# A change to a kernel

A Trainium2 kernel in raw Bass. Each change is traced through the code before it is run; then its result is given, and at the end why.

## The inputs

From the reference program:

~~~python
D_MODEL = 1024
BATCH = 1
SEQ = 256
DEPTH = 2
DEC_BATCH = 1
DEC_SEQ = 512
PAST_LEN = 128
GRID_W = 64
HEAD_DIM = 64
AXIAL_DIM = HEAD_DIM // 2
GQA_HEADS = 8
GQA_KV_HEADS = 2
GQA_GROUP = GQA_HEADS // GQA_KV_HEADS
DIFF_HEADS = 4
DIFF_V_DIM = 2 * HEAD_DIM
GQA_Q = GQA_HEADS * HEAD_DIM
GQA_KV = GQA_KV_HEADS * HEAD_DIM
DIFF_QK = DIFF_HEADS * 2 * HEAD_DIM
DIFF_V = DIFF_HEADS * DIFF_V_DIM
MIX_WIDTH = GQA_Q + DIFF_V
IN_WIDTH = GQA_Q + 2 * GQA_KV + 2 * DIFF_QK + DIFF_V
SPLITS = (GQA_Q, GQA_Q + GQA_KV, GQA_Q + 2 * GQA_KV, GQA_Q + 2 * GQA_KV + DIFF_QK, GQA_Q + 2 * GQA_KV + 2 * DIFF_QK)
D_FF = ((8 * D_MODEL + 3 * 256 - 1) // (3 * 256)) * 256
ROPE_THETA = 10000.0
Q_BLOCK = 128
NORM_EPS = 1e-6
DIFF_NORM_EPS = 1e-5
kernel_name = "hybrid_gqa_axial_diffattn_encoder"
_drawn_inputs = setup_inputs
def setup_inputs(seed: int = 0) -> dict:
    key = jax.random.key(seed)
    ks = jax.random.split(key, 18)
    f32 = jnp.float32
    def gain(k, shape):
        return 1.0 + 0.02 * jax.random.normal(k, shape, f32)
    return {
        "x_prompt": jax.random.normal(ks[0], (BATCH, SEQ, D_MODEL), f32),
        "x_sample": jax.random.normal(ks[1], (DEC_BATCH, DEC_SEQ, D_MODEL), f32),
        "w_in": jax.random.normal(ks[2], (DEPTH, D_MODEL, IN_WIDTH), f32) * D_MODEL ** -0.5,
        "w_out": jax.random.normal(ks[3], (DEPTH, MIX_WIDTH, D_MODEL), f32) * MIX_WIDTH ** -0.5,
        "attn_norm": gain(ks[4], (DEPTH, D_MODEL)),
        "gqa_q_norm": gain(ks[5], (DEPTH, HEAD_DIM)),
        "gqa_k_norm": gain(ks[6], (DEPTH, HEAD_DIM)),
        "diff_lambda_q1": 0.1 * jax.random.normal(ks[7], (DEPTH, HEAD_DIM), f32),
        "diff_lambda_k1": 0.1 * jax.random.normal(ks[8], (DEPTH, HEAD_DIM), f32),
        "diff_lambda_q2": 0.1 * jax.random.normal(ks[9], (DEPTH, HEAD_DIM), f32),
        "diff_lambda_k2": 0.1 * jax.random.normal(ks[10], (DEPTH, HEAD_DIM), f32),
        "diff_sub_norm": gain(ks[11], (DEPTH, DIFF_V_DIM)),
        "ffn_norm": gain(ks[12], (DEPTH, D_MODEL)),
        "w_gate_up": jax.random.normal(ks[13], (DEPTH, D_MODEL, 2 * D_FF), f32) * D_MODEL ** -0.5,
        "w_down": jax.random.normal(ks[14], (DEPTH, D_FF, D_MODEL), f32) * D_FF ** -0.5,
        "final_norm": gain(ks[15], (D_MODEL,)),
    }
def setup_inputs(seed=0):
    import zlib
    import numpy as np
    out = dict(_drawn_inputs(seed))
    spreads = {}
    factors = {'gqa_q_norm': 8.0,
     'gqa_k_norm': 8.0,
     'diff_lambda_q2': 4.136,
     'diff_sub_norm': 3.656,
     'ffn_norm': 3.2,
     'final_norm': 2.842}
    for name, (base, spread) in spreads.items():
        noise = np.random.default_rng([zlib.crc32(name.encode()), seed]).standard_normal(out[name].shape)
        drawn = base * np.exp(spread * noise) if base else spread * noise
        out[name] = __import__('jax').numpy.asarray(drawn.astype(out[name].dtype))
    for name, factor in factors.items():
        out[name] = (out[name] * factor).astype(out[name].dtype)
    return out
~~~

## The kernel

This version passes the check below. Parts that the changes do not touch are left out, as marked.

~~~python
import concourse.bass as bass
from concourse import mybir
from contextlib import ExitStack
# ... lines 4 to 9 stand in the diff
P = 128
D = 1024
KT = D // P
T_PROMPT, T_SAMPLE = 2, 4
T = T_PROMPT + T_SAMPLE
TOK = T * P
HALF_TOK = TOK // 2
L = 2
HD = 64
GQA_Q, GQA_KV, DIFF_QK, DIFF_V = 512, 128, 512, 512
FF = 2816
FT = FF // P
EPS, SUB_EPS = 1e-6, 1e-5
# ... lines 23 to 38 stand in the diff
          diff_sub_norm, gains, w_gate_up, w_down, ident_c, rope_c, laminit_c, y_prompt, y_sample):
    ctx = ExitStack()
    with ctx:
        def sb(name, shape, dt=F32, where=ctx):
            return where.enter_context(nc.sbuf_tensor(name, shape, dt))
        class Signal:
            def __init__(self, name, per, credit=0):
                self.sem = ctx.enter_context(nc.semaphore(name))
                self.per, self.credit = per, credit
            def at(self, l, k):
                return l * self.per + (self.credit + 1 + k)
# ... lines 50 to 54 left out
        w_lo = [sb(f"w_lo{s}", [P, 1024], F32R) for s in range(SPLIT)]
# ... lines 56 to 62 stand in the diff
        rope_g = sb("rope_g", [P, 4, 4, HD])
        qk_gain = sb("qk_gain", [P, 2, L, HD])
        lam_in = stage[:, 5, :].rearrange("p (i l d) -> p i l d", i=4, l=L)
        lam_prod = stage[:, 4, 0:2 * L * HD].rearrange("p (s l d) -> p s l d", s=2, l=L)
# ... lines 67 to 75 stand in the diff
        ss = sb("ss", [P, 1])
# ... lines 77 to 83 left out
        sub_eps = sb("sub_eps", [P, 1])
# ... lines 85 to 98 stand in the diff
            k_lo = sb("k_lo", [P, TOK], F32R, attn)
            mix = sb("mix", [P, T, P], F32, attn)
        with ExitStack() as ffn:
# ... lines 102 to 107 stand in the diff
        BANK_PT, BANK_O, BANK_M = 4, 6, 7
# ... lines 109 to 115 left out
        setup = Signal("setup", 0)
        half_set = Signal("half_set", 0)
# ... lines 118 to 128 left out
        headsq_done = Signal("headsq_done", 2 * T)
        hss_done = Signal("hss_done", 2 * T)
# ... lines 131 to 134 left out
        rope_t_done = Signal("rope_t_done", 4 * T)
# ... lines 136 to 159 stand in the diff
        out_done = Signal("out_done", 2 * T)
        gate_done = Signal("gate_done", FT)
        up_done = Signal("up_done", FT)
# ... lines 163 to 170 left out
        for g, (_, _, k, _) in enumerate(PROJ):
# ... lines 172 to 192 left out
        def spread(ap, axis, n):
            shape = list(ap.shape)
            return ap.unsqueeze(axis).broadcast_to(shape[:axis] + [n] + shape[axis:])
        def one(ap):
# ... lines 197 to 202 stand in the diff
        wdn = w_down.rearrange("l (k p) c -> l p k c", p=P)
        @block.sync
        def _(sp):
# ... lines 206 to 245 left out
        def _(pool):
# ... lines 247 to 252 left out
            for i, src in enumerate((gqa_q_norm, gqa_k_norm)):
                pool.dma_start(qk_gain[:, i, :, :].rearrange("p l d -> p (l d)"),
                               row(src.rearrange("l d -> (l d)"))).then_inc(const_loaded.sem, 16)
            for i, src in enumerate((lq1, lk1, lq2, lk2)):
                pool.dma_start(lam_in[:, i, :, :].rearrange("p l d -> p (l d)"),
                               row(src.rearrange("l d -> (l d)"))).then_inc(const_loaded.sem, 16)
            pool.dma_start(sub_all[:, :, :].rearrange("p l d -> p (l d)"),
# ... lines 260 to 266 stand in the diff
                pool.wait_ge(sums_ready.sem, sums_ready.at(l, e))
# ... lines 268 to 270 left out
            def norm(l, m):
                for t in range(T):
# ... lines 273 to 279 stand in the diff
                pool.dma_start(gain[:, :], row(gains[at(l * 2 + 1), :].rearrange("o c -> (o c)"))).then_inc(gain_loaded.sem, 16)
                for g in range(2):
                    heads = PROJ[g][3]
# ... lines 283 to 298 left out
        def _(act):
            def high(l, n0, turn, used, event):
                act.wait_ge(w_loaded[n0 % RAW].sem, (l * (CHUNKS // RAW) + (turn + 1)) * 16)
                act.wait_ge(used.sem, used.at(l, event))
                act.activation(w_hi[n0 % SPLIT][:, :], w_raw[n0 % RAW][:, :], ACT.Copy).then_inc(w_hi_done.sem, 1)
# ... lines 304 to 321 left out
            def copy_qkT(l, g, t):
# ... lines 323 to 325 left out
                act.activation(qkT[:, b0:b0 + nb, t * P:(t + 1) * P],
                               bank[:, BANK_T + t % 2, 0:nb * P].rearrange("p (k q) -> p k q", q=P),
                               ACT.Copy).then_inc(qkT_done.sem, 1)
            def read_projection(l, g, t, heads):
                e = g * T + t
# ... lines 331 to 384 stand in the diff
                norm(l, 0)
                n = 0
                for g, (c0, cols, k, heads) in enumerate(PROJ):
                    for kk in range(0, KT, k):
# ... lines 389 to 392 left out
                        for t in range(T):
                            if t == 3 and last:
                                high_at(l, n + 2)
                            if last:
                                read_projection(l, g, t, heads)
                        if not last:
# ... lines 399 to 410 stand in the diff
                norm(l, 1)
                f0 = 0
                for q, F in enumerate(FF_GROUPS):
                    nb = FFN_BASE[q]
                    with act.Fori(0, F // 2) as i:
                        for j in range(2):
                            e = i * 2 + (f0 + j)
                            act.wait_ge(gate_done.sem, gate_done.at(l, e))
                            act.wait_ge(actT_lo_done.sem, actT_lo_done.at(l, e - 2))
# ... lines 420 to 431 stand in the diff
                    f0 += F
            for t in range(T):
                act.wait_ge(x_added.sem, x_added.at(L, -T + t))
                act.wait_ge(ms_done.sem, ms_done.at(L, t - 1))
# ... lines 436 to 438 left out
        def _(dve):
# ... lines 440 to 443 left out
            def norm(l, m):
                dve.wait_ge(gain_loaded.sem, (l * 2 + (m + 1)) * 16)
                for t in range(T + 1):
                    if t < T:
# ... lines 448 to 451 left out
                        dve.scalar_tensor_tensor(h_row[:, t % 3, :], x[:, t, :], rstd[:, :], gain[:, :], ALU.mult,
                                                 ALU.mult).then_inc(h_ready.sem, 1)
                    if t:
                        for b in range(2):
                            e = 2 * (m * T + t - 1) + b
                            dve.wait_ge(hT_hi_done.sem, hT_hi_done.at(l, e))
# ... lines 458 to 464 stand in the diff
                dve.wait_ge(proj_done.sem, proj_done.at(l, e))
                if g < 2:
                    dve.wait_ge(headsq_done.sem, headsq_done.at(l, e))
                    dve.tensor_reduce(hss[:, 0:heads], headsq[:, 0:W].rearrange("p (h d) -> p h d", d=HD), AX.X,
# ... lines 469 to 475 stand in the diff
                                      bank[:, t, 0:W].rearrange("p (h d) -> p h d", d=HD),
                                      spread(hrstd[:, 0:heads], 2, HD), ALU.mult).then_inc(xn_done.sem, 1)
# ... lines 478 to 506 left out
                else:
                    dve.tensor_tensor(stage[:, t, :], xn[:, :], rope_t[:, :], ALU.add).then_inc(rot_ready.sem, 1)
            def row_max(l, e, t):
                S = seq_of(t)[1]
                b = t % 2
# ... lines 512 to 571 stand in the diff
            def add_to_x(l, e, done, ed, t, c):
                dve.wait_ge(done.sem, done.at(l, ed))
                xs = x[:, t, c * COLS:(c + 1) * COLS]
                dve.tensor_tensor(xs, xs, bank[:, t, :], ALU.add).then_inc(x_added.sem, 1)
# ... lines 576 to 585 stand in the diff
            dve.wait_ge(x_loaded.sem, 16 * T)
            dve.sem_inc(x_added.sem, T)
            dve.wait_ge(const_loaded.sem, 16 * 10)
            pairs = lam_in[:, :, :, :].rearrange("p (s a) l d -> p s a (l d)", a=2)
            dve.tensor_tensor(lam_prod[:, :, :, :].rearrange("p s l d -> p s (l d)"), pairs[:, :, 0, :], pairs[:, :, 1, :],
                              ALU.mult).then_inc(setup.sem, 1)
            dve.wait_ge(setup.sem, 1)
            dve.tensor_reduce(lam_sum[:, :, :], lam_prod[:, :, :, :], AX.X, ALU.add).then_inc(setup.sem, 1)
# ... lines 594 to 603 stand in the diff
                    g = one(qk_gain[:, i, at(l), :])
                    dve.tensor_tensor(rope_g[:, 2 * i, :, :], rope[:, 2, :, :], spread(g, 1, 4), ALU.mult)
# ... lines 606 to 616 left out
# ... lines 617 to 635 stand in the diff
# ... lines 636 to 676 left out
        def _(pe):
# ... lines 678 to 695 left out
            def rows_product(l, t, n0, k, kt0, cols, srcT, first, last):
                hi, lo = chunk(n0, k)
                a_hi, a_lo = srcT
                for kk in range(k):
# ... lines 700 to 769 stand in the diff
            with pe.Fori(0, L) as l:
                n = 0
                transpose_rows(l, 0, 0)
                for g, (c0, cols, k, heads) in enumerate(PROJ):
                    for kk in range(0, KT, k):
                        pe.wait_ge(w_lo_done.sem, w_lo_done.at(l, n))
                        for t in range(T):
# ... lines 777 to 787 left out
                            if kk == 0 and g:
# ... lines 789 to 792 left out
                                for b in range(N_BLOCKS[g - 1]):
                                    last = pe.transpose(bank[:, BANK_T + t % 2, b * P:(b + 1) * P],
# ... lines 795 to 805 stand in the diff
# ... lines 806 to 858 left out
def _shape_constants():
# ... lines 860 to 870 left out
    tables = np.stack([np.concatenate([tc, tc], 1), np.concatenate([-ts, ts], 1),
# ... lines 872 to 878 stand in the diff
# ... lines 879 to 894 left out
~~~

## The check

Each version is built for the chip and then run in the instruction-level simulator with its race detector on. The run must end, and the outputs must be finite and agree with the reference within bounds. A version can fail by a data race, a semaphore race, a deadlock, NaN or inf, wrong values, a read of memory that it has not written, or a refusal by the build. The simulator fills memory that was never written with NaN and refuses most reads of bytes that still belong to an earlier tile.

## Change 1, to the kernel above

~~~diff
--- before.py
+++ after.py
@@ -4,6 +4,7 @@
 F32 = mybir.dt.float32
 F32R = mybir.dt.float32r
 BF16 = mybir.dt.bfloat16
+F16 = mybir.dt.float16
 ALU = mybir.AluOpType
 ACT = mybir.ActivationFunctionType
 AX = mybir.AxisListType
@@ -23,16 +24,17 @@
 PAIRS = 8
 COLS = 512
 PROJ = [(0, 512, 2, 8), (512, 256, 4, 2), (768, 512, 2, 8), (1280, 512, 2, 8), (1792, 512, 2, 0)]
-FIRST_BLOCK = [0, 4, 6, 10]
+FIRST_BLOCK = [0, 8, 4, 10]
 N_BLOCKS = [4, 2, 4, 4]
 FF_GROUPS = [8, 8, 6]
 CHUNKS_IN = sum(KT // k for _, _, k, _ in PROJ)
 CHUNKS_OUT = 2 * KT // 2
 FFN_BASE = [CHUNKS_IN + CHUNKS_OUT + sum(3 * f for f in FF_GROUPS[:q]) for q in range(3)]
 CHUNKS = CHUNKS_IN + CHUNKS_OUT + 3 * FT
-RAW = 4
+RAW = 2
 SPLIT = 2
 assert CHUNKS % RAW == 0
+P_SCALE = 2.0 ** 14
 def seq_of(t):
     return (0, T_PROMPT * P, t) if t < T_PROMPT else (T_PROMPT * P, T_SAMPLE * P, t - T_PROMPT)
 def build(nc, x_prompt, x_sample, w_in, w_out, gqa_q_norm, gqa_k_norm, lq1, lk1, lq2, lk2,
@@ -56,7 +58,7 @@
         stage = sb("stage", [P, T, COLS])
         h_row = stage[:, :, :].rearrange("p (s a) c -> p s (a c)", a=2)
         prob = stage[:, 0:4, :].rearrange("p (b h) c -> p b h c", h=2)
-        probT = stage[:, 4:6, :].rearrange("p h (k q) -> p h k q", q=P)
+        probT = stage[:, 4:6, :].bitcast(F16).rearrange("p h (s k q) -> p h s k q", s=2, q=P)
         gain = sb("gain", [P, D])
         ident = sb("ident", [P, P])
         rope = sb("rope", [P, 4, 4, HD])
@@ -67,9 +69,9 @@
         lam_sum = sb("lam_sum", [P, 2, L])
         lam_exp = sb("lam_exp", [P, 2, L])
         lam_dif = sb("lam_dif", [P, L])
-        neg_lam = sb("neg_lam", [P, L])
+        lam_w = sb("lam_w", [P, 3, L])
         laminit = sb("laminit", [P, 2, L])
-        neg_lam_l = sb("neg_lam_l", [P, 1])
+        map_w = sb("map_w", [P, 2])
         sub_all = sb("sub_all", [P, L, P])
         sub_gain = sb("sub_gain", [P, P])
         headsq = sb("headsq", [P, COLS])
@@ -85,14 +87,14 @@
         neg_max = sb("neg_max", [P, 2, 2])
         row_sum = sb("row_sum", [P, 2, 2])
         inv_sum = sb("inv_sum", [P, 3, 2])
-        neg_w2 = sb("neg_w2", [P, 1])
+        row_w = sb("row_w", [P, 2])
         oss = sb("oss", [P, 1])
         oms = sb("oms", [P, 1])
         orstd = sb("orstd", [P, 1])
         xn = sb("xn", [P, COLS])
         with ExitStack() as attn:
             qkT = sb("qkT", [P, 14, TOK], F32, attn)
-            v = sb("v", [P, T, 640], F32, attn)
+            v = [sb(f"v{i}", [P, T, 640], BF16, attn) for i in range(3)]
             q_hi = sb("q_hi", [P, TOK], F32R, attn)
             q_lo = sb("q_lo", [P, TOK], F32R, attn)
             k_hi = sb("k_hi", [P, TOK], F32R, attn)
@@ -102,6 +104,7 @@
             actT_hi = sb("actT_hi", [P, max(FF_GROUPS), TOK], F32R, ffn)
             actT_lo = sb("actT_lo", [P, max(FF_GROUPS), TOK], F32R, ffn)
             silu = sb("silu", [P, 2, 2, HALF_TOK], F32, ffn)
+        v_rest_gqa = headsq[:, COLS - P:COLS]
         rope_t = mix[:, 0:4, :].rearrange("p a b -> p (a b)")
         bank = ctx.enter_context(nc.psum_tensor("bank", [P, 8, 512], F32))
         BANK_T = 6
@@ -136,24 +139,27 @@
         rot_ready = Signal("rot_ready", 4 * T)
         rot_tr = Signal("rot_tr", 4 * T)
         qkT_done = Signal("qkT_done", 4 * T)
-        v_done = Signal("v_done", 2 * T)
-        qk_hi_done = Signal("qk_hi_done", PAIRS)
-        qk_split = Signal("qk_split", PAIRS)
+        v0_done = Signal("v0_done", 2 * T)
+        v_rest = Signal("v_rest", 2 * T)
+        v1_done = Signal("v1_done", 2 * T)
+        v2_done = Signal("v2_done", 2 * T)
+        qk_hi_done = Signal("qk_hi_done", 2 * PAIRS)
+        qk_split = Signal("qk_split", 2 * PAIRS)
         scores_done = Signal("scores_done", PAIRS * T)
         max_done = Signal("max_done", PAIRS * T)
-        exp_done = Signal("exp_done", PAIRS * T, credit=2)
+        exp_done = Signal("exp_done", PAIRS * T)
         inv_done = Signal("inv_done", PAIRS * T)
-        w2_done = Signal("w2_done", 4 * T)
+        row_w_done = Signal("row_w_done", 4 * T)
         p2_done = Signal("p2_done", 4 * T)
         p_comb = Signal("p_comb", 4 * T)
-        pT_tr = Signal("pT_tr", PAIRS * T, credit=2)
-        pT_act = Signal("pT_act", PAIRS * T)
-        pT_dve = Signal("pT_dve", 4 * T)
+        pT_tr = [Signal("pT_tr0", PAIRS * T), Signal("pT_tr1", 4 * T)]
+        pT_hi = [Signal("pT_hi0", PAIRS * T), Signal("pT_hi1", 4 * T)]
+        pT_lo = [Signal("pT_lo0", PAIRS * T), Signal("pT_lo1", 4 * T)]
         o_done = Signal("o_done", PAIRS * T, credit=1)
         oss_done = Signal("oss_done", 4 * T)
         oms_done = Signal("oms_done", 4 * T)
         orstd_done = Signal("orstd_done", 4 * T)
-        mix_ready = Signal("mix_ready", PAIRS * T, credit=1)
+        mix_ready = Signal("mix_ready", PAIRS * T, credit=3)
         mix_tr = Signal("mix_tr", 2 * PAIRS)
         mixT_hi_done = Signal("mixT_hi_done", 2 * PAIRS)
         mixT_lo_done = Signal("mixT_lo_done", 2 * PAIRS, credit=1)
@@ -197,6 +203,7 @@
             return ap.rearrange("p o c -> p (o c)")
         def at(i, n=1):
             return bass.ds(i, n)
+        PARTS = (slice(0, T_PROMPT * P), slice(T_PROMPT * P, TOK))
         win = w_in.rearrange("l (k p) c -> l p k c", p=P)
         wout = w_out.rearrange("l (k p) c -> l p k c", p=P)
         wgu = w_gate_up.rearrange("l (k p) c -> l p k c", p=P)
@@ -260,7 +267,6 @@
                            row(diff_sub_norm.rearrange("l d -> (l d)"))).then_inc(const_loaded.sem, 16)
             pool.memset(neg_half[:, :], -0.5).then_inc(half_set.sem, 1)
             pool.memset(eps_col[:, :], EPS).then_inc(half_set.sem, 1)
-            pool.memset(sub_eps[:, :], 2 * SUB_EPS).then_inc(half_set.sem, 1)
             def inverse_rms(l, e, sums, sums_ready, mean, mean_ready, out, out_ready, eps, used, used_event):
                 if used is not None:
                     pool.wait_ge(used.sem, used.at(l, used_event))
@@ -273,7 +279,7 @@
                     e = m * T + t
                     inverse_rms(l, e, ss[:, :], ss_done, ms[:, :], ms_done, rstd[:, :], rstd_done, eps_col[:, 0:1],
                                 h_ready if e else None, e - 1)
-            pool.wait_ge(half_set.sem, 3)
+            pool.wait_ge(half_set.sem, 2)
             with pool.Fori(0, L) as l:
                 norm(l, 0)
                 pool.wait_ge(h_ready.sem, h_ready.at(l, T - 1))
@@ -331,54 +337,79 @@
                 if g == 2 or g == 3:
                     return
                 act.wait_ge(proj_done.sem, proj_done.at(l, e))
-                if g == 4:
-                    act.activation(v[:, t, P:P + DIFF_V], bank[:, t, :], ACT.Copy).then_inc(v_done.sem, 1)
-                    return
                 if g == 1:
-                    act.activation(v[:, t, 0:P], bank[:, t, P:2 * P], ACT.Copy).then_inc(v_done.sem, 1)
-                if e:
-                    act.wait_ge(hss_done.sem, hss_done.at(l, e - 1))
-                act.activation(headsq[:, 0:heads * HD], bank[:, t, 0:heads * HD],
-                               ACT.Square, scale=HD ** -0.5).then_inc(headsq_done.sem, 1)
-            def exps(l, e, t):
+                    act.activation(v[0][:, t, 0:P], bank[:, t, P:2 * P], ACT.Copy).then_inc(v0_done.sem, 1)
+                elif g == 4:
+                    act.activation(v[0][:, t, P:P + DIFF_V], bank[:, t, :], ACT.Copy).then_inc(v0_done.sem, 1)
+                if g < 2:
+                    if e:
+                        act.wait_ge(hss_done.sem, hss_done.at(l, e - 1))
+                    act.activation(headsq[:, 0:heads * HD], bank[:, t, 0:heads * HD],
+                                   ACT.Square, scale=HD ** -0.5).then_inc(headsq_done.sem, 1)
+                if g in (1, 4):
+                    e = t if g == 1 else T + t
+                    act.wait_ge(v_rest.sem, v_rest.at(l, e))
+                    out, rest = (v[1][:, t, 0:P], v_rest_gqa) if g == 1 else (v[1][:, t, P:P + DIFF_V], headsq[:, :])
+                    act.activation(out, rest, ACT.Copy).then_inc(v1_done.sem, 1)
+            def exps(l, e, t, last_use):
                 S = seq_of(t)[1]
                 b = t % 2
                 act.wait_ge(max_done.sem, max_done.at(l, e))
-                act.wait_ge(pT_tr.sem, pT_tr.at(l, e - 2))
+                if last_use is not None:
+                    act.wait_ge(last_use.sem, last_use.at(l, e - 2))
                 act.activation(prob[:, b, 0, 0:S], bank[:, 2 * b, 0:S], ACT.Exp, bias=neg_max[:, b, 0:1],
                                accum_out=row_sum[:, b, 0:1])
                 act.activation(prob[:, b, 1, 0:S], bank[:, 2 * b + 1, 0:S], ACT.Exp, bias=neg_max[:, b, 1:2],
                                accum_out=row_sum[:, b, 1:2]).then_inc(exp_done.sem, 1)
-            def mixT_high(l, p, e, part):
+            def split_high(l, p, part, qb, kb):
+                cols = PARTS[part]
+                act.activation(q_hi[:, cols], one(qkT[:, at(qb), cols]), ACT.Copy, scale=HD ** -0.5)
+                act.activation(k_hi[:, cols], one(qkT[:, at(kb), cols]), ACT.Copy).then_inc(qk_hi_done.sem, 1)
+            def mixT_high(l, p, part):
                 t0, n = (0, 2) if part == 0 else (2, 4)
-                act.wait_ge(mix_tr.sem, mix_tr.at(l, 2 * e + part))
+                act.wait_ge(mix_tr.sem, mix_tr.at(l, p * 2 + part))
                 act.activation(one(hT_hi[:, at(p), t0 * P:(t0 + n) * P]), bank[:, BANK_M, 0:n * P],
                                ACT.Copy).then_inc(mixT_hi_done.sem, 1)
-            def pair(l, p, e0, gqa, qb, kb):
-                act.activation(q_hi[:, :], one(qkT[:, at(qb), :]), ACT.Copy, scale=HD ** -0.5)
-                act.activation(k_hi[:, :], one(qkT[:, at(kb), :]), ACT.Copy).then_inc(qk_hi_done.sem, 1)
-                exps(l, e0, 0)
-                exps(l, e0 + 1, 1)
+            def probT_high(l, e, t, h, b):
+                nk = seq_of(t)[1] // P
+                act.wait_ge(pT_tr[h].sem, pT_tr[h].at(l, e))
+                act.activation(probT[:, b, 0, 0:nk, :],
+                               bank[:, BANK_PT + b, 0:nk * P].rearrange("p (k q) -> p k q", q=P), ACT.Copy,
+                               scale=P_SCALE).then_inc(pT_hi[h].sem, 1)
+            def pair(l, p, gqa, following):
+                e0 = p * T
+                last_use = pT_tr[1 if gqa else 0]
                 for t in range(T + 1):
-                    if t < T:
-                        nk = seq_of(t)[1] // P
-                        act.wait_ge(pT_tr.sem, pT_tr.at(l, e0 + t))
-                        act.wait_ge(o_done.sem, o_done.at(l, e0 + t - 1))
-                        if gqa:
-                            src, dst = bank[:, BANK_PT, 0:nk * P], probT[:, 0, 0:nk, :]
-                        else:
-                            src, dst = bank[:, BANK_PT + t % 2, 0:nk * P], probT[:, t % 2, 0:nk, :]
-                        act.activation(dst, src.rearrange("p (k q) -> p k q", q=P), ACT.Copy).then_inc(pT_act.sem, 1)
+                    if not gqa and t < T:
+                        for u in ((0, 1) if t == 0 else (t + 1,) if t + 1 < T else ()):
+                            S = seq_of(u)[1]
+                            act.wait_ge(row_w_done.sem, row_w_done.at(l, e0 + (u - 4 * T)))
+                            act.activation(prob[:, u % 2, 1, 0:S], prob[:, u % 2, 1, 0:S], ACT.Copy,
+                                           scale=row_w[:, 1:2]).then_inc(p2_done.sem, 1)
                     if not gqa and t:
-                        act.wait_ge(o_done.sem, o_done.at(l, e0 + t - 1))
-                        act.wait_ge(mix_ready.sem, mix_ready.at(l, e0 + t - 2))
-                        act.activation(headsq[:, 0:P], bank[:, BANK_O, 0:P], ACT.Square, scale=1 / 8,
+                        act.wait_ge(o_done.sem, o_done.at(l, e0 + (t - 1)))
+                        act.wait_ge(mix_ready.sem, mix_ready.at(l, e0 + (t - 2)))
+                        act.activation(headsq[:, 0:P], bank[:, BANK_O, 0:P], ACT.Square, scale=1 / 8 / P_SCALE,
                                        accum_out=oss[:, :]).then_inc(oss_done.sem, 1)
+                    if gqa and t < T:
+                        act.wait_ge(o_done.sem, o_done.at(l, e0 + (t - 1)))
+                        probT_high(l, e0 + t, t, 0, 0)
+                        probT_high(l, e0 + t, t, 1, 1)
                     if t + 2 < T:
-                        exps(l, e0 + t + 2, t + 2)
+                        exps(l, e0 + (t + 2), t + 2, last_use)
+                    elif t < T and following:
+                        exps(l, e0 + (t + 2), t + 2 - T, last_use)
+                    if not gqa and t < T:
+                        act.wait_ge(o_done.sem, o_done.at(l, e0 + (t - 2)))
+                        probT_high(l, e0 + t, t, 0, t % 2)
+                    if following and t == 2:
+                        split_high(l, p + 1, 0, *following)
+                    if following and t == 4:
+                        act.wait_ge(scores_done.sem, scores_done.at(l, e0 + (T - 1)))
+                        split_high(l, p + 1, 1, *following)
                     if t == 3:
-                        mixT_high(l, p, p, 0)
-                mixT_high(l, p, p, 1)
+                        mixT_high(l, p, 0)
+                mixT_high(l, p, 1)
             with act.Fori(0, L) as l:
                 high_at(l, 0)
                 high_at(l, 1)
@@ -399,12 +430,16 @@
                             high_at(l, n + 2)
                         n += 1
                 act.wait_ge(qkT_done.sem, qkT_done.at(l, 4 * T - 1))
+                split_high(l, 0, 0, 0, 8)
+                split_high(l, 0, 1, 0, 8)
+                exps(l, 0, 0, None)
+                exps(l, 1, 1, None)
                 with act.Fori(0, 2) as kv:
                     with act.Fori(0, 2) as r:
-                        p = kv * 2 + r
-                        pair(l, p, kv * (2 * T) + r * T, True, p, kv + 4)
-                with act.Fori(0, 4) as h:
-                    pair(l, h + 4, h * T + 4 * T, False, h + 6, h + 10)
+                        pair(l, kv * 2 + r, True, (kv * 2 + r + 1, kv + r + 8))
+                with act.Fori(4, 7) as p:
+                    pair(l, p, False, (p + 1, p + 7))
+                pair(l, 7, False, None)
                 for _ in range(CHUNKS_OUT):
                     high_at(l, n + 2)
                     n += 1
@@ -420,12 +455,12 @@
                             act.activation(silu[:, j, :, :], bank[:, 4 * j:4 * j + 2, 0:HALF_TOK],
                                            ACT.Silu).then_inc(silu_done.sem, 1)
                             m = nb + 2 * j + 2
-                            high(l, m, i + m // RAW, gate_done, e)
+                            high(l, m, i * (4 // RAW) + m // RAW, gate_done, e)
                             act.wait_ge(act_ready.sem, act_ready.at(l, e))
                             act.activation(one(actT_hi[:, at(i * 2 + j), :]),
                                            silu[:, j, :, :].rearrange("p a b -> p (a b)"),
                                            ACT.Copy).then_inc(actT_hi_done.sem, 1)
-                            high(l, m + 1, i + (m + 1) // RAW, up_done, e)
+                            high(l, m + 1, i * (4 // RAW) + (m + 1) // RAW, up_done, e)
                     for m in range(nb + 2 * F, nb + 3 * F):
                         if m + 2 < CHUNKS:
                             high_at(l, m + 2)
@@ -458,7 +493,17 @@
                             dst = (slice(None), slice(4 * b, 4 * b + 4), slice((t - 1) * P, t * P))
                             dve.tensor_tensor(hT_lo[dst], bank[:, BANK_T + b, :].rearrange("p (k q) -> p k q", q=P),
                                               hT_hi[dst].bitcast(F32), ALU.subtract).then_inc(hT_lo_done.sem, 1)
+            def value_parts(l, e, t, cols, src, rest):
+                dve.wait_ge(v0_done.sem, v0_done.at(l, e))
+                if e:
+                    dve.wait_ge(v2_done.sem, v2_done.at(l, e - 1))
+                dve.tensor_tensor(rest, src, v[0][:, t, cols], ALU.subtract).then_inc(v_rest.sem, 1)
+                dve.wait_ge(v1_done.sem, v1_done.at(l, e))
+                dve.tensor_tensor(v[2][:, t, cols], rest, v[1][:, t, cols], ALU.subtract).then_inc(v2_done.sem, 1)
             def rotate(l, g, t, heads):
+                if g == 4:
+                    value_parts(l, T + t, t, slice(P, P + DIFF_V), bank[:, t, :], headsq[:, :])
+                    return
                 e = g * T + t
                 pos = seq_of(t)[2]
                 W = heads * HD
@@ -469,7 +514,7 @@
                                       ALU.add).then_inc(hss_done.sem, 1)
                     dve.wait_ge(hrstd_done.sem, hrstd_done.at(l, e))
                     if g == 1:
-                        dve.wait_ge(v_done.sem, v_done.at(l, t))
+                        value_parts(l, t, t, slice(0, P), bank[:, t, P:2 * P], v_rest_gqa)
                     if e:
                         dve.wait_ge(rot_ready.sem, rot_ready.at(l, e - 1))
                     dve.tensor_tensor(xn[:, 0:W].rearrange("p (h d) -> p h d", d=HD),
@@ -512,60 +557,79 @@
                 dve.wait_ge(scores_done.sem, scores_done.at(l, e))
                 dve.tensor_reduce(neg_max[:, b, :], bank[:, 2 * b:2 * b + 2, 0:S], AX.X, ALU.max,
                                   negate=True).then_inc(max_done.sem, 1)
-            def combine(l, e, ed, t, gqa):
+            def inverse_sums(l, e, t, gqa):
+                dve.wait_ge(exp_done.sem, exp_done.at(l, e))
+                dve.wait_ge(mix_ready.sem, mix_ready.at(l, e - 3))
+                dve.reciprocal(inv_sum[:, t % 3, :], row_sum[:, t % 2, :]).then_inc(inv_done.sem, 1)
+                if not gqa:
+                    dve.wait_ge(inv_done.sem, inv_done.at(l, e))
+                    dve.tensor_tensor(row_w[:, :], inv_sum[:, t % 3, :], map_w[:, :], ALU.mult).then_inc(row_w_done.sem, 1)
+            def combine(l, e, t):
                 S = seq_of(t)[1]
                 b = t % 2
-                dve.wait_ge(exp_done.sem, exp_done.at(l, e))
-                dve.reciprocal(inv_sum[:, t % 3, :], row_sum[:, b, :]).then_inc(inv_done.sem, 1)
-                if gqa:
-                    return
-                dve.wait_ge(inv_done.sem, inv_done.at(l, e))
-                dve.tensor_tensor(neg_w2[:, :], inv_sum[:, t % 3, 1:2], neg_lam_l[:, :], ALU.mult).then_inc(w2_done.sem, 1)
-                dve.wait_ge(w2_done.sem, w2_done.at(l, ed))
-                dve.tensor_scalar(prob[:, b, 1, 0:S], prob[:, b, 1, 0:S], neg_w2[:, :], None,
-                                  ALU.mult).then_inc(p2_done.sem, 1)
-                dve.wait_ge(p2_done.sem, p2_done.at(l, ed))
-                dve.scalar_tensor_tensor(prob[:, b, 0, 0:S], prob[:, b, 0, 0:S], inv_sum[:, t % 3, 0:1],
+                dve.wait_ge(p2_done.sem, p2_done.at(l, e - 4 * T))
+                dve.scalar_tensor_tensor(prob[:, b, 0, 0:S], prob[:, b, 0, 0:S], row_w[:, 0:1],
                                          prob[:, b, 1, 0:S], ALU.mult, ALU.add).then_inc(p_comb.sem, 1)
+            def probT_low(l, e, t, h, b):
+                nk = seq_of(t)[1] // P
+                dve.wait_ge(pT_hi[h].sem, pT_hi[h].at(l, e))
+                dve.scalar_tensor_tensor(probT[:, b, 1, 0:nk, :],
+                                         bank[:, BANK_PT + b, 0:nk * P].rearrange("p (k q) -> p k q", q=P), P_SCALE,
+                                         probT[:, b, 0, 0:nk, :], ALU.mult, ALU.subtract).then_inc(pT_lo[h].sem, 1)
+            def split_low(l, p, part, qb, kb):
+                cols = PARTS[part]
+                dve.wait_ge(qk_hi_done.sem, qk_hi_done.at(l, p * 2 + part))
+                dve.scalar_tensor_tensor(q_lo[:, cols], one(qkT[:, at(qb), cols]), HD ** -0.5,
+                                         q_hi[:, cols].bitcast(F32), ALU.mult, ALU.subtract)
+                dve.tensor_tensor(k_lo[:, cols], one(qkT[:, at(kb), cols]), k_hi[:, cols].bitcast(F32),
+                                  ALU.subtract).then_inc(qk_split.sem, 1)
             def mixT_low(l, p, part):
                 t0, n = (0, 2) if part == 0 else (2, 4)
-                dve.wait_ge(mixT_hi_done.sem, mixT_hi_done.at(l, 2 * p + part))
+                dve.wait_ge(mixT_hi_done.sem, mixT_hi_done.at(l, p * 2 + part))
                 dve.tensor_tensor(one(hT_lo[:, at(p), t0 * P:(t0 + n) * P]), bank[:, BANK_M, 0:n * P],
                                   one(hT_hi[:, at(p), t0 * P:(t0 + n) * P]).bitcast(F32),
                                   ALU.subtract).then_inc(mixT_lo_done.sem, 1)
-            def pair(l, p, e0, ed0, gqa, qb, kb):
-                dve.wait_ge(qk_hi_done.sem, qk_hi_done.at(l, p))
-                dve.scalar_tensor_tensor(q_lo[:, :], one(qkT[:, at(qb), :]), HD ** -0.5, q_hi[:, :].bitcast(F32),
-                                         ALU.mult, ALU.subtract)
-                dve.tensor_tensor(k_lo[:, :], one(qkT[:, at(kb), :]), k_hi[:, :].bitcast(F32),
-                                  ALU.subtract).then_inc(qk_split.sem, 1)
-                row_max(l, e0, 0)
-                row_max(l, e0 + 1, 1)
-                combine(l, e0, ed0, 0, gqa)
+            def take_product(l, e, u, gqa):
+                if gqa:
+                    dve.wait_ge(o_done.sem, o_done.at(l, e))
+                    dve.scalar_tensor_tensor(mix[:, u, :].rearrange("p (h d) -> p h d", d=HD),
+                                             bank[:, BANK_O, 0:P].rearrange("p (h d) -> p h d", d=HD), 1 / P_SCALE,
+                                             spread(inv_sum[:, u % 3, :], 2, HD), ALU.mult,
+                                             ALU.mult).then_inc(mix_ready.sem, 1)
+                else:
+                    dve.wait_ge(orstd_done.sem, orstd_done.at(l, e - 4 * T))
+                    dve.scalar_tensor_tensor(mix[:, u, :], bank[:, BANK_O, 0:P], orstd[:, :], sub_gain[:, :],
+                                             ALU.mult, ALU.mult).then_inc(mix_ready.sem, 1)
+            def pair(l, p, gqa, following):
+                e0 = p * T
                 for t in range(T + 1):
+                    if t == 0:
+                        inverse_sums(l, e0, 0, gqa)
+                        if not gqa:
+                            combine(l, e0, 0)
                     if t + 1 < T:
-                        combine(l, e0 + t + 1, ed0 + t + 1, t + 1, gqa)
-                    if gqa and t < T:
-                        nk = seq_of(t)[1] // P
-                        dve.wait_ge(pT_tr.sem, pT_tr.at(l, e0 + t))
-                        dve.wait_ge(o_done.sem, o_done.at(l, e0 + t - 1))
-                        dve.tensor_copy(probT[:, 1, 0:nk, :], bank[:, BANK_PT + 1, 0:nk * P].rearrange(
-                            "p (k q) -> p k q", q=P)).then_inc(pT_dve.sem, 1)
-                    if t:
-                        u = t - 1
-                        e = e0 + u
-                        if gqa:
-                            dve.wait_ge(o_done.sem, o_done.at(l, e))
-                            dve.wait_ge(inv_done.sem, inv_done.at(l, e))
-                            dve.tensor_tensor(mix[:, u, :].rearrange("p (h d) -> p h d", d=HD),
-                                              bank[:, BANK_O, 0:P].rearrange("p (h d) -> p h d", d=HD),
-                                              spread(inv_sum[:, u % 3, :], 2, HD), ALU.mult).then_inc(mix_ready.sem, 1)
-                        else:
-                            dve.wait_ge(orstd_done.sem, orstd_done.at(l, ed0 + u))
-                            dve.scalar_tensor_tensor(mix[:, u, :], bank[:, BANK_O, 0:P], orstd[:, :], sub_gain[:, :],
-                                                     ALU.mult, ALU.mult).then_inc(mix_ready.sem, 1)
+                        inverse_sums(l, e0 + (t + 1), t + 1, gqa)
                     if t + 2 < T:
-                        row_max(l, e0 + t + 2, t + 2)
+                        row_max(l, e0 + (t + 2), t + 2)
+                    elif t < T and following:
+                        row_max(l, e0 + (t + 2), t + 2 - T)
+                    if gqa:
+                        if t:
+                            take_product(l, e0 + (t - 1), t - 1, gqa)
+                        if t < T:
+                            probT_low(l, e0 + t, t, 0, 0)
+                            probT_low(l, e0 + t, t, 1, 1)
+                    else:
+                        if t + 1 < T:
+                            combine(l, e0 + (t + 1), t + 1)
+                        if t < T:
+                            probT_low(l, e0 + t, t, 0, t % 2)
+                        if t:
+                            take_product(l, e0 + (t - 1), t - 1, gqa)
+                    if following and t == 2:
+                        split_low(l, p + 1, 0, *following)
+                    if following and t == 4:
+                        split_low(l, p + 1, 1, *following)
                     if t == 3:
                         mixT_low(l, p, 0)
                 mixT_low(l, p, 1)
@@ -576,10 +640,8 @@
             dve.sem_inc(w_lo_done.sem, RAW)
             dve.sem_inc(w_used.sem, 1)
             dve.sem_inc(down_done.sem, 1)
-            dve.sem_inc(exp_done.sem, 2)
-            dve.sem_inc(pT_tr.sem, 2)
             dve.sem_inc(o_done.sem, 1)
-            dve.sem_inc(mix_ready.sem, 1)
+            dve.sem_inc(mix_ready.sem, 3)
             dve.sem_inc(mixT_lo_done.sem, 1)
             dve.sem_inc(act_ready.sem, 2)
             dve.sem_inc(actT_lo_done.sem, 2)
@@ -594,10 +656,20 @@
             dve.wait_ge(lam_exp_done.sem, 1)
             dve.tensor_tensor(lam_dif[:, :], lam_exp[:, 1, :], lam_exp[:, 0, :], ALU.subtract).then_inc(setup.sem, 1)
             dve.wait_ge(setup.sem, 3)
-            dve.tensor_tensor(neg_lam[:, :], lam_dif[:, :], laminit[:, 0, :], ALU.subtract).then_inc(setup.sem, 1)
+            dve.tensor_tensor(lam_dif[:, :], lam_dif[:, :], laminit[:, 0, :], ALU.subtract).then_inc(setup.sem, 1)
             dve.wait_ge(setup.sem, 4)
+            dve.tensor_scalar(lam_w[:, 0, :], lam_dif[:, :], -1.0, 1.0, ALU.mult, ALU.max).then_inc(setup.sem, 1)
+            dve.wait_ge(setup.sem, 5)
+            dve.tensor_tensor(lam_w[:, 0, :], lam_w[:, 0, :], lam_dif[:, :], ALU.max).then_inc(setup.sem, 1)
+            dve.wait_ge(setup.sem, 6)
+            dve.reciprocal(lam_w[:, 1, :], lam_w[:, 0, :]).then_inc(setup.sem, 1)
+            dve.wait_ge(setup.sem, 7)
+            dve.tensor_tensor(lam_w[:, 2, :], lam_w[:, 1, :], lam_dif[:, :], ALU.mult).then_inc(setup.sem, 1)
+            dve.tensor_tensor(lam_w[:, 0, :], lam_w[:, 1, :], lam_w[:, 1, :], ALU.mult).then_inc(setup.sem, 1)
+            dve.wait_ge(setup.sem, 9)
             with dve.Fori(0, L) as l:
-                dve.tensor_copy(neg_lam_l[:, :], neg_lam[:, at(l)])
+                dve.tensor_copy(map_w[:, :], lam_w[:, 1:3, at(l)].rearrange("p s l -> p (s l)"))
+                dve.tensor_scalar(sub_eps[:, :], lam_w[:, 0, at(l)], 2 * SUB_EPS, None, ALU.mult)
                 dve.tensor_tensor(sub_gain[:, :], one(sub_all[:, at(l), :]), laminit[:, 1, at(l)].broadcast_to([P, P]),
                                   ALU.mult)
                 for i in range(2):
@@ -617,19 +689,23 @@
                 n = 0
                 for g, (c0, cols, k, heads) in enumerate(PROJ):
                     for kk in range(0, KT, k):
-                        last = kk == KT - k and g < 4
+                        last = kk == KT - k
                         for t in range(3 if last else 0):
                             rotate(l, g, t, heads)
                         low(l, n + 2, n + 2)
                         for t in range(3 if last else T, T):
                             rotate(l, g, t, heads)
                         n += 1
+                split_low(l, 0, 0, 0, 8)
+                split_low(l, 0, 1, 0, 8)
+                row_max(l, 0, 0)
+                row_max(l, 1, 1)
                 with dve.Fori(0, 2) as kv:
                     with dve.Fori(0, 2) as r:
-                        p = kv * 2 + r
-                        pair(l, p, kv * (2 * T) + r * T, 0, True, p, kv + 4)
-                with dve.Fori(0, 4) as h:
-                    pair(l, h + 4, h * T + 4 * T, h * T, False, h + 6, h + 10)
+                        pair(l, kv * 2 + r, True, (kv * 2 + r + 1, kv + r + 8))
+                with dve.Fori(4, 7) as p:
+                    pair(l, p, False, (p + 1, p + 7))
+                pair(l, 7, False, None)
                 for c in range(2):
                     for kk in range(0, KT, 2):
                         if kk == KT - 2:
@@ -700,70 +776,70 @@
                     i = mm3(bank[:, t, 0:cols], a_hi[:, kt0 + kk, t * P:(t + 1) * P], a_lo[:, kt0 + kk, t * P:(t + 1) * P],
                             hi[:, kk, :], lo[:, kk, :], first and kk == 0, last and kk == k - 1)
                 return i
-            def scores(l, e, t, p):
+            def scores(l, e, t, split, banks_used):
                 k0, S, _ = seq_of(t)
                 b = t % 2
-                pe.wait_ge(exp_done.sem, exp_done.at(l, e - 2))
+                if split is not None:
+                    pe.wait_ge(qk_split.sem, qk_split.at(l, split))
+                if banks_used:
+                    pe.wait_ge(exp_done.sem, exp_done.at(l, e - 2))
                 for h in range(2):
                     rows = slice(h * HD, (h + 1) * HD)
                     i = mm3(bank[:, 2 * b + h, 0:S], q_hi[rows, t * P:(t + 1) * P], q_lo[rows, t * P:(t + 1) * P],
                             k_hi[rows, k0:k0 + S], k_lo[rows, k0:k0 + S], True, True)
                 i.then_inc(scores_done.sem, 1)
-            def transpose_mix(l, p, e0, part):
+            def transpose_mix(l, p, part):
                 t0, n = (0, 2) if part == 0 else (2, 4)
-                pe.wait_ge(mix_ready.sem, mix_ready.at(l, e0 + t0 + n - 1))
-                pe.wait_ge(mixT_lo_done.sem, mixT_lo_done.at(l, 2 * p + part - 1))
+                pe.wait_ge(mix_ready.sem, mix_ready.at(l, p * T + (t0 + n - 1)))
+                pe.wait_ge(mixT_lo_done.sem, mixT_lo_done.at(l, p * 2 + (part - 1)))
                 for t in range(n):
                     last = pe.transpose(bank[:, BANK_M, t * P:(t + 1) * P], mix[:, t0 + t, :], ident[:, :])
                 last.then_inc(mix_tr.sem, 1)
-            def pair(l, p, e0, ed0, gqa, vcol):
-                pe.wait_ge(v_done.sem, v_done.at(l, 2 * T - 1))
-                pe.wait_ge(qk_split.sem, qk_split.at(l, p))
-                scores(l, e0, 0, p)
-                scores(l, e0 + 1, 1, p)
-                for t in range(T + 1):
+            def transpose_prob(l, e, t, gqa):
+                b = t % 2
+                nk = seq_of(t)[1] // P
+                if gqa:
+                    pe.wait_ge(exp_done.sem, exp_done.at(l, e))
+                else:
+                    pe.wait_ge(p_comb.sem, p_comb.at(l, e - 4 * T))
+                    if t >= 2:
+                        pe.wait_ge(pT_lo[0].sem, pT_lo[0].at(l, e - 2))
+                for h in range(2 if gqa else 1):
+                    if gqa and t:
+                        pe.wait_ge(pT_lo[h].sem, pT_lo[h].at(l, e - 1))
+                    for k in range(nk):
+                        last = pe.transpose(bank[:, BANK_PT + (h if gqa else b), k * P:(k + 1) * P],
+                                            prob[:, b, h, k * P:(k + 1) * P], ident[:, :])
+                    last.then_inc(pT_tr[h].sem, 1)
+            def product(l, e, t, gqa, vcol):
+                k0, S, _ = seq_of(t)
+                pe.wait_ge(mix_ready.sem, mix_ready.at(l, e - 1))
+                for h in range(2 if gqa else 1):
+                    pe.wait_ge(pT_lo[h].sem, pT_lo[h].at(l, e))
+                    width = HD if gqa else P
+                    out = bank[:, BANK_O, h * width:(h + 1) * width]
+                    b = h if gqa else t % 2
+                    terms = [(k, a, i) for k in range(S // P) for a, i in ((0, 0), (0, 1), (0, 2), (1, 0), (1, 1))]
+                    for k, a, i in terms:
+                        last = pe.matmul(out, probT[:, b, a, k, :], v[i][:, k0 // P + k, at(vcol, width)],
+                                         start=(k, a, i) == terms[0], stop=(k, a, i) == terms[-1])
+                last.then_inc(o_done.sem, 1)
+            def pair(l, p, gqa, following, vcol):
+                e0 = p * T
+                for t in range(T):
                     if t + 2 < T:
-                        scores(l, e0 + t + 2, t + 2, p)
-                    if t < T:
-                        e = e0 + t
-                        b = t % 2
-                        nk = seq_of(t)[1] // P
-                        if gqa:
-                            pe.wait_ge(exp_done.sem, exp_done.at(l, e))
-                            if t:
-                                pe.wait_ge(pT_act.sem, pT_act.at(l, e - 1))
-                                pe.wait_ge(pT_dve.sem, pT_dve.at(l, e - 1))
-                        else:
-                            pe.wait_ge(p_comb.sem, p_comb.at(l, ed0 + t))
-                            if t >= 2:
-                                pe.wait_ge(pT_act.sem, pT_act.at(l, e - 2))
-                        for h in range(2 if gqa else 1):
-                            dst = BANK_PT + (h if gqa else b)
-                            for k in range(nk):
-                                last = pe.transpose(bank[:, dst, k * P:(k + 1) * P],
-                                                    prob[:, b, h, k * P:(k + 1) * P], ident[:, :])
-                        last.then_inc(pT_tr.sem, 1)
+                        scores(l, e0 + (t + 2), t + 2, p * 2 + 1 if t == 0 else None, True)
+                    elif following and t == 4:
+                        scores(l, e0 + T, 0, p * 2 + 2, True)
                     if t:
-                        u = t - 1
-                        e = e0 + u
-                        k0, S, _ = seq_of(u)
-                        nk, kt0 = S // P, k0 // P
-                        pe.wait_ge(pT_act.sem, pT_act.at(l, e))
-                        pe.wait_ge(mix_ready.sem, mix_ready.at(l, e - 1))
-                        if gqa:
-                            pe.wait_ge(pT_dve.sem, pT_dve.at(l, e))
-                            for h in range(2):
-                                for k in range(nk):
-                                    last = pe.matmul(bank[:, BANK_O, h * HD:(h + 1) * HD], probT[:, h, k, :],
-                                                     v[:, kt0 + k, at(vcol, HD)], start=k == 0, stop=k == nk - 1)
-                        else:
-                            for k in range(nk):
-                                last = pe.matmul(bank[:, BANK_O, 0:P], probT[:, u % 2, k, :],
-                                                 v[:, kt0 + k, at(vcol, P)], start=k == 0, stop=k == nk - 1)
-                        last.then_inc(o_done.sem, 1)
+                        product(l, e0 + (t - 1), t - 1, gqa, vcol)
+                    transpose_prob(l, e0 + t, t, gqa)
                     if t == 3:
-                        transpose_mix(l, p, e0, 0)
-                transpose_mix(l, p, e0, 1)
+                        transpose_mix(l, p, 0)
+                if following:
+                    scores(l, e0 + (T + 1), 1, None, True)
+                product(l, e0 + (T - 1), T - 1, gqa, vcol)
+                transpose_mix(l, p, 1)
             hT = (hT_hi, hT_lo)
             actT = (actT_hi, actT_lo)
             pe.wait_ge(const_loaded.sem, 16 * 10)
@@ -795,11 +871,15 @@
                                                         stage[:, t, b * P:(b + 1) * P], ident[:, :])
                                 last.then_inc(rot_tr.sem, 1)
                         n += 1
+                pe.wait_ge(v2_done.sem, v2_done.at(l, 2 * T - 1))
+                scores(l, 0, 0, 0, False)
+                scores(l, 1, 1, None, False)
                 with pe.Fori(0, 2) as kv:
                     with pe.Fori(0, 2) as r:
-                        pair(l, kv * 2 + r, kv * (2 * T) + r * T, 0, True, kv * HD)
-                with pe.Fori(0, 4) as h:
-                    pair(l, h + 4, h * T + 4 * T, h * T, False, h * P + P)
+                        pair(l, kv * 2 + r, True, True, kv * HD)
+                with pe.Fori(4, 7) as p:
+                    pair(l, p, False, True, p * P - 3 * P)
+                pair(l, 7, False, False, 4 * P)
                 pe.wait_ge(mixT_lo_done.sem, mixT_lo_done.at(l, 2 * PAIRS - 1))
                 for c in range(2):
                     for kk in range(0, KT, 2):
@@ -872,7 +952,7 @@
                        np.concatenate([rc, rc, cc, cc], 1), np.concatenate([-rs, rs, -cs, cs], 1)])
     rope = np.ascontiguousarray(tables.reshape(4, T_SAMPLE, P, HD).transpose(2, 0, 1, 3)).astype(f)
     init = [0.8 - 0.6 * math.exp(-0.3 * l) for l in range(L)]
-    laminit = np.broadcast_to(np.array([init, [(1.0 - i) * math.sqrt(2.0) for i in init]], f), (P, 2, L)).copy()
+    laminit = np.broadcast_to(np.array([init, [(1.0 - i) * math.sqrt(2.0) / P_SCALE for i in init]], f), (P, 2, L)).copy()
     return {"ident": np.eye(P, dtype=f), "rope": rope, "laminit": laminit}
 def kernel(**inputs):
     import numpy as _np
~~~

### Trace

1. Diff in order.
- Adds `F16`. `FIRST_BLOCK` becomes [0, 8, 4, 10], `RAW` 4 to 2, and `P_SCALE` = 2^14.
- `probT` is an F16 view of `stage[:, 4:6]` with a hi/lo axis. `neg_lam`, `neg_lam_l`, `neg_w2` become `lam_w`, `map_w`, `row_w`.
- `v` becomes three BF16 tensors; `v_rest_gqa` aliases `headsq` columns 384..511.
- Signals: `v0_done`, `v_rest`, `v1_done`, `v2_done`; doubled `qk_*`; paired `pT_tr/hi/lo`; `exp_done` and `pT_tr` lose credits, `mix_ready` gets 3.
- Pool: `sub_eps` memset dropped, wait 3 to 2.
- ACT, DVE, PE: value splitting, a pair body that prefetches the next pair, loops over p, FFN turn formula.
- DVE setup: lambda normalisation. Host: `laminit` row 1 divided by `P_SCALE`.

2. Blocks. Groups take qkT blocks 0-3 (gqa q), 8-9 (gqa k), 4-7 (diff q), 10-13 (diff k). Pair 0 uses (0, 8). The following tuples `(kv * 2 + r + 1, kv + r + 8)` give (1,8), (2,9), (3,9), (4,10); `(p + 1, p + 7)` gives (5,11), (6,12), (7,13). All correct. vcol `p * P - 3 * P` is 128 at p=4, 384 at p=6; p=7 gets 512. Correct.

3. RAW = 2. CHUNKS = 18+8+66 = 92, divisible by 2. FFN bases are 26, 50, 74. Each FFN trip moves 4 chunks, so a slot advances 2 turns: `i * (4 // RAW)` matches. The credit uses `RAW` in `dve.sem_inc(w_lo_done.sem, RAW)`; its Signal line and the sync engine's loads are left out. Space: `v` goes from 15360 to 23040 bytes, +7680. If `w_raw` has RAW slots of 4096 bytes it frees 8192; its line is left out.

4. Value split, group 1, t. ACT copies v[0], squares, then waits `v_rest`. Does DVE read the same PSUM bank during the square? DVE waits `headsq_done` before its reduce, and `value_parts` comes after, so the square is finished. The residual sits in columns 384..511, the square in 0..127: disjoint. DVE rewrites the residual only after `v1_done(e)`. Group 4 uses all of `headsq`; its earlier readers are on DVE, and ACT's next writer is the diff square, behind `o_done`, behind PE's `v2_done` wait. Counts: 6+6 per layer = 2T.
Can it lock with `low(l, n + 2, n + 2)`? DVE rotates t=0..2, then low; ACT issues the high at t==3 before reading 3. Both orders agree. DVE's `last` now includes g=4; ACT's line for `last` is left out, but its g==4 branch stands in `read_projection`.

5. Lambda. `setup` counts: 4 for lam_dif, 5, 6 (max with the negative and 1), 7 reciprocal, 8 and 9; each consumer waits for its producer. With m = max(1, |lam|), map_w = (1/m, -lam/m) and eps = 2·SUB_EPS/m². The square scale `1 / 8 / P_SCALE` yields 2·mean of the unscaled product; the gain carries sqrt(2)/P_SCALE. The normalised result is unchanged. Combined probabilities stay at most 2, so 2^15 fits fp16. Is `sub_eps` ready for pool? DVE writes it at the loop head, and pool's use follows `oss_done`, far behind later DVE increments. Rewrite at l=1 follows DVE's `orstd_done` waits. `lam_w[:, 1:3, at(l)]` merges a stride-2 dim with a size-1 dim; whether the builder merges it is not shown.

6. GQA pair, p=0, t=0. PE: scores(2) waits `qk_split` index 1 and exp_done(0), then the transposes. DVE: sums 0 and 1, row_max(2), probT_low twice. ACT: probT_high twice, exps(2). t=1: PE scores(3), product(0) after pT_lo(0). DVE take(0) on o_done(0). ACT waits o_done(0), then goes high. No cycle.
t=4: PE scores(6) needs split index 2, produced at t=2 on ACT and DVE. t=5: DVE row_max(7) needs scores(7), which PE issues after product(4) and transpose(5); those need mix_ready(3), pT_lo(4), exp_done(5), all from t≤4. It closes.

7. Is q_hi overwritten too early? Part 0 is rewritten by ACT at t=2, after exps(1) consumed max_done(1), hence after scores(0) and (1). Part 1 follows `scores_done.at(l, e0 + (T - 1))`. Splits total 2+14 = 16 = 2·PAIRS.

8. Removed `inv_done` wait in gqa. take(u) reads inv_sum[u%3]. `o_done(u)` depends on pT_lo(u), a DVE instruction issued after inverse_sums(u). The Trainium skill gives DVE a strict FIFO queue, and warns that the pipeline drain after each op does not make a same-engine read-after-write safe; here a semaphore chain runs through a later DVE instruction, and many others stand between. Reuse: inverse_sums(e) waits mix_ready(e-3), T is a multiple of 3. At e=0, l=0 this is value 1, met by credit 3; at l=1, value 49.
row_sum and neg_max: row_max(t+2) follows inverse_sums(t+1), which waited exp_done(t+1); exps(t+2) waits that max. At t=5, inverse_sums(5) has already run. Safe.

9. Diff pair. row_w is single. inverse_sums(t+1) comes after combine(t), which waited p2_done(t), so ACT has read column 1. t=0: ACT p2(0), then p2(1); DVE sum 0, combine 0, sum 1, row_max(2), combine 1. PE scores(2), transpose(0) on p_comb(0). ACT exps(2) waits pT_tr[0](0), available. t=5: row_max(7) needs transpose(5), which needs p_comb(5) from t=4 and pT_lo(3). t=6: square(5) on o_done(5), then orstd and take(5). Closed.

10. Slots at the gqa-to-diff step. product(23) reads both probT slots, while probT_high(24) waits only o_done(22). Does it overwrite? It also waits `pT_tr[0]` at 24, whose transposes PE issues after product(23); the Trainium skill's TensorE page says matmuls complete in program order. Safe; slot 1 likewise. prob: exps(24), (25) wait pT_tr[1] at 22, 23, the last of 24. Banks 4 and 5: the preceding product waited the lo reads. Bank 6: product waits mix_ready(e-1). Bank 7: mixT_lo_done.

11. mix reuse: take(0) of pair p+1 needs its o_done, after both transposes of pair p on PE.

12. Product. `terms` has five entries per k, with start only on the first and stop on the last. Two heads share bank 6 in sequence: the second start clears bits but not data, per the Trainium skill's PSUM page, and the first group is finished. The operands are F16 by BF16; the Trainium skill does not say that two 2-byte types may not mix. Accuracy: 22 bits by 24 bits, dropped term about 2^-27. gqa output is rescaled by `1 / P_SCALE`.

13. First scores: `banks_used` False for e 0 and 1, and PE waits v2_done(2T-1) before writing banks 0-3; ACT and DVE reads are behind it. Later exp_done(e-2) starts at e=2, so no credit is needed.

14. Weighing. No fault found. What remains is build risk: the mixed-type matmul, the size-1 merge, unseen weight loading. The riskiest new access is the probT overwrite at e=24, closed by `act.wait_ge(pT_tr[h].sem, pT_tr[h].at(l, e))`. The forecast is a pass.

Verdict before the run: it passes the check (chance of passing: 80 in 100).

### Result

The version passed the check.

## Why change 1 passed

A near version failed with a data race:

~~~text
RaceCondition: Single-core race (core 0)
WRITE(inv_sum) without proper synchronization with prior op READ(inv_sum) which is DVE instruction #214, but this WRITE is only synchronized with DVE instructions through #213.
Prior Instruction I-3096 : DVE TensorScalarPtr wait:S[o_done]>=R[DVE_tmp_3071] out=[dt.float32@mix_set:[[768, 128], [1, 128]]] in=[dt.float32@bank_set+3072:[[4096, 128], [1, 128]], 0.00006103515625, dt.float32@inv_sum_set:[[6, 128], [1, 2], [0, 64]]] op0=AluOpType.mult reverse0=False op1=AluOpType.mult reverse1=False apply_transpose=False is_tensor_scalar_addr=False is_scalar_tensor_tensor=True is_tensor_tensor_scan=False negate_second_output=False  update:S[mix_ready]++1
[cut]
~~~

From that version to this one:

~~~diff
--- before.py
+++ after.py
@@ -160,5 +160,5 @@
         oms_done = Signal("oms_done", 4 * T)
         orstd_done = Signal("orstd_done", 4 * T)
-        mix_ready = Signal("mix_ready", PAIRS * T, credit=1)
+        mix_ready = Signal("mix_ready", PAIRS * T, credit=3)
         mix_tr = Signal("mix_tr", 2 * PAIRS)
         mixT_hi_done = Signal("mixT_hi_done", 2 * PAIRS)
@@ -456,10 +456,10 @@
                                            ACT.Silu).then_inc(silu_done.sem, 1)
                             m = nb + 2 * j + 2
-                            high(l, m, i + m // RAW, gate_done, e)
+                            high(l, m, i * (4 // RAW) + m // RAW, gate_done, e)
                             act.wait_ge(act_ready.sem, act_ready.at(l, e))
                             act.activation(one(actT_hi[:, at(i * 2 + j), :]),
                                            silu[:, j, :, :].rearrange("p a b -> p (a b)"),
                                            ACT.Copy).then_inc(actT_hi_done.sem, 1)
-                            high(l, m + 1, i + (m + 1) // RAW, up_done, e)
+                            high(l, m + 1, i * (4 // RAW) + (m + 1) // RAW, up_done, e)
                     for m in range(nb + 2 * F, nb + 3 * F):
                         if m + 2 < CHUNKS:
@@ -560,4 +560,5 @@
             def inverse_sums(l, e, t, gqa):
                 dve.wait_ge(exp_done.sem, exp_done.at(l, e))
+                dve.wait_ge(mix_ready.sem, mix_ready.at(l, e - 3))
                 dve.reciprocal(inv_sum[:, t % 3, :], row_sum[:, t % 2, :]).then_inc(inv_done.sem, 1)
                 if not gqa:
@@ -641,5 +642,5 @@
             dve.sem_inc(down_done.sem, 1)
             dve.sem_inc(o_done.sem, 1)
-            dve.sem_inc(mix_ready.sem, 1)
+            dve.sem_inc(mix_ready.sem, 3)
             dve.sem_inc(mixT_lo_done.sem, 1)
             dve.sem_inc(act_ready.sem, 2)
~~~

The easiest place to break is the reuse of `inv_sum[:, t % 3, :]`. `inverse_sums` for e overwrites the slot that `take_product` for e-3 read.

In the kernel before the change, `row_max` stood after the read in each trip. `exps` waits for `max_done`, and `combine` waited for `exp_done`, so the reciprocal was ordered behind the read. The change moves `row_max` ahead of `take_product`. That chain now reaches only the instruction before the read, and no other wait covers it.

The near version's message fits: the read is DVE #214, synchronized only through #213. The read is the gqa `take_product` of slot 0 (factor 0.00006103515625 = 1/`P_SCALE`). #213 is likely `row_max`, and the writer likely the reciprocal three tiles later.

The two versions also differ in the turn formula of the FFN `high` calls, which does not touch `inv_sum`. The line that closes this race is `dve.wait_ge(mix_ready.sem, mix_ready.at(l, e - 3))`. With credit 3 it asks for l*48 + e + 1, exactly the count after the read for e-3. At l=0, e=0 it asks for 1, which `dve.sem_inc(mix_ready.sem, 3)` meets.

The rule comes from the message: the checker wants a wait or an explicit drain even between DVE instructions. The VectorE page describes a pipeline drain after each op, but adds that a next op that is not held starts earlier; here two `probT_low` calls stand between the read and the overwrite. Harm on a chip is therefore unlikely, but not run.

The trace in hindsight. The forecast was right. Step 8 decided it: "inverse_sums(e) waits mix_ready(e-3)", with values 1 and 49, both correct on recount. It did not note that moving `row_max` ahead of `take_product` made this wait necessary.

Step 4 is false in "its earlier readers are on DVE". ACT also reads part of `headsq` through `v_rest_gqa`, in `act.activation(out, rest, ACT.Copy)`. That read is closed by `dve.wait_ge(v1_done.sem, v1_done.at(l, e))`.

The pass settles, for build and simulator, the fp16 by bf16 matmul, the size-1 merge in `map_w`, and the space. Step 3 (weight slots and loads) and step 4 (ACT's `last`) rested on left-out lines.

To carry over. When instructions of one engine are reordered around a rotating buffer, recheck which semaphore chain puts each overwrite behind the last read of its slot. This checker does not accept DVE program order for it.
